# A change to a kernel

A Trainium2 kernel in Tile for eight cores. Each change is traced through the code before it is run; then its result is given, and at the end why.

## The inputs

From the reference program:

~~~python
D_MODEL = 2048
BATCH = 1
SEQ = 256
DEPTH = 2
N_EVEN = (DEPTH + 1) // 2
N_ODD = DEPTH // 2
DN_ALPHA = (2.0 * DEPTH) ** 0.25
DN_BETA = (8.0 * DEPTH) ** -0.25
LN_EPS = 1e-5
CS_BLOCK = 128
POOL_WIDTH = D_MODEL // 2
POOL_WINDOWS = (2, 4, 8, 16)
POOL_GROUPS = len(POOL_WINDOWS)
POOL_GROUP_DIM = POOL_WIDTH // POOL_GROUPS
SB_HEADS = 8
SB_HEAD_DIM = (D_MODEL - POOL_WIDTH) // SB_HEADS
SB_WIDTH = SB_HEADS * SB_HEAD_DIM
SB_BLOCK = 128
EVEN_IN = POOL_WIDTH + 3 * SB_WIDTH
EVEN_MIX = POOL_WIDTH + SB_WIDTH
SGU_WIDTH = D_MODEL
SGU_GROUPS = 8
SGU_GROUP_DIM = SGU_WIDTH // SGU_GROUPS
SGU_CHUNK = 128
ODD_IN = 2 * SGU_WIDTH
FFN_DIM = 5632
N_EXPERTS = 8
TOP_K = 2
EXPERT_DIM = 1408
kernel_name = 'hybrid_pool_stickbreak_sgu_moe_deepnorm'
_first_inputs = setup_float32
_narrow_inputs = setup_float32
~~~

The reference program's inputs, by name, type and shape, before any split over the cores:

~~~text
x: bfloat16 [1, 256, 2048]
even_w_in: bfloat16 [1, 2048, 4096]
even_pool_w: bfloat16 [1, 4, 256, 256]
even_pool_scale: bfloat16 [1, 1024]
even_w_out: bfloat16 [1, 2048, 2048]
even_ln1_g: bfloat16 [1, 2048]
even_ln1_b: bfloat16 [1, 2048]
even_ffn_w_gu: bfloat16 [1, 2048, 11264]
even_ffn_w_down: bfloat16 [1, 5632, 2048]
even_ln2_g: bfloat16 [1, 2048]
even_ln2_b: bfloat16 [1, 2048]
odd_w_in: bfloat16 [1, 2048, 4096]
odd_sgu_ln_g: bfloat16 [1, 2048]
odd_sgu_ln_b: bfloat16 [1, 2048]
odd_sgu_w: bfloat16 [1, 8, 128, 128]
odd_sgu_b: bfloat16 [1, 8, 128]
odd_w_out: bfloat16 [1, 2048, 2048]
odd_ln1_g: bfloat16 [1, 2048]
odd_ln1_b: bfloat16 [1, 2048]
odd_router: bfloat16 [1, 2048, 8]
odd_moe_w_gu: bfloat16 [1, 8, 2048, 2816]
odd_moe_w_down: bfloat16 [1, 8, 1408, 2048]
odd_ln2_g: bfloat16 [1, 2048]
odd_ln2_b: bfloat16 [1, 2048]
~~~

## The kernel

This version passes the check below. Parts that the changes do not touch are left out, as marked.

~~~python
import math
import numpy as np
from concourse import mybir
import concourse.bass as bass
BF = mybir.dt.bfloat16
F32 = mybir.dt.float32
I32 = mybir.dt.int32
ACT = mybir.ActivationFunctionType
ALU = mybir.AluOpType
AX = mybir.AxisListType
G8 = [list(range(8))]
ALPHA = 4.0 ** 0.25
EPS = 1e-5
NEG = -30000.0
A8 = ("core_a", "core_b", "hbm")
def input_shard_spec():
    return {
        "even_pool_w": (None, ("core_a", "core_b"), None, "hbm"),
        "even_pool_scale": (None, A8),
        "odd_sgu_ln_g": (None, A8),
        "odd_sgu_ln_b": (None, A8),
        "odd_sgu_w": (None, A8, None, None),
        "odd_sgu_b": (None, A8, None),
        "odd_moe_w_gu": (None, A8, None, None),
        "odd_moe_w_down": (None, A8, None, None),
    }
# ... lines 27 to 40 left out
def kernel(tc, ins, outs):
    nc = tc.nc
    V, S, P, T = nc.vector, nc.scalar, nc.gpsimd, nc.tensor
# ... lines 44 to 58 left out
    def WA(name, n, off):
        return wa.tile([128, 16, n], BF, name=name, offset=off)
    def WB(name):
        return wb.tile([128, 2048], BF, name=name, tag="wb")
    SYNC, NOSYNC = mybir.DependencyClass.Sync, mybir.DependencyClass.NoSync
    def after(i, j, cls=NOSYNC):
        tc.add_manual_dep(i.ins, j.ins.name, mybir.DependencyInfo(cls, mybir.DependencyReason.DATA), reason="order")
    chain, pend = [], []
    DEPTH = 3.1
    hold = {"md"}
    def wload(us, out, in_, key=None):
        pend.append((us, out, in_, key))
# ... lines 71 to 89 left out
    def loads(us, ev=None):
        while us > 0 and pend and pend[0][3] not in hold:
            u = emit(ev)
            us -= u
            if u:
                ev = None
    def need(key):
        while any(p[3] == key for p in pend):
            emit()
# ... lines 99 to 118 left out
    band = cpool.tile([128, 2, 256], BF, name="band")
    nc.sync.dma_start(out=band[:], in_=band_d[bass.ds(pid, 1)].rearrange("a p h t -> (a p) h t"))
    poolw = cpool.tile([128, 2, 128], BF, name="poolw")
    nc.sync.dma_start(out=poolw[:], in_=ins["even_pool_w"][0, 0].rearrange("(j p) d -> p j d", p=128))
    prow = cpool.tile([1, 128], BF, name="prow")
    nc.sync.dma_start(out=prow[0:1, :], in_=ins["even_pool_scale"][0:1, :])
    ident = cpool.tile([128, 128], BF, name="ident")
    sel = cpool.tile([128, 16], BF, name="sel")
    trile = cpool.tile([128, 128], BF, name="trile")
    trilt = cpool.tile([128, 128], BF, name="trilt")
    ones_b = cpool.tile([128, 128], BF, name="ones_b")
    tri_ge = cpool.tile([128, 128], F32, name="tri_ge")
    ones = cpool.tile([128, 128], F32, name="ones")
    amask = ap_.tile([128, 384], F32, name="amask", tag="recv0")
    meanm = cpool.tile([128, 128], F32, name="meanm")
    iota = cpool.tile([128, 256], F32, name="iota")
    id32 = cpool.tile([128, 32], F32, name="id32")
    cboth = cpool.tile([128, 2], F32, name="cboth")
    V.memset(ones_b[:], 1.0)
    P.affine_select(out=ident[:], in_=ones_b[:], pattern=[[-1, 128]], compare_op=ALU.is_equal, fill=0.0, base=0, channel_multiplier=1)
# ... lines 139 to 144 left out
        P.affine_select(out=amask[:, o:o + 128], in_=amask[:, o:o + 128], pattern=[[1, 128]], compare_op=ALU.is_gt, fill=NEG, base=0, channel_multiplier=-1)
    P.affine_select(out=tri_ge[:], in_=ones[:], pattern=[[-1, 128]], compare_op=ALU.is_ge, fill=0.0, base=0, channel_multiplier=1)
    P.tensor_copy(out=id32[:], in_=ident[:, 0:32])
    P.affine_select(out=trile[:], in_=ones_b[:], pattern=[[1, 128]], compare_op=ALU.is_ge, fill=0.0, base=0, channel_multiplier=-1)
    P.affine_select(out=trilt[:], in_=ones_b[:], pattern=[[1, 128]], compare_op=ALU.is_gt, fill=0.0, base=0, channel_multiplier=-1)
# ... lines 150 to 153 left out
    vrow1 = cpool.tile([32, 128], BF, name="vrow1")
    vrow2 = cpool.tile([96, 128], BF, name="vrow2")
    lnk = ("even_ln1", "even_ln2", "odd_ln1", "odd_ln2")
    brow = ap_.tile([128, 256], BF, name="brow", tag="brow")
    brz = ap_.tile([128, 512], BF, name="brz", tag="brz")
# ... lines 159 to 168 left out
    FJ = [(o, slice(64 if o == 256 else 0, 128)) for o in (0, 128, 256, 320, 448, 576)]
    lazy = {}
    def lz(key, mk, idx):
        def f():
            if key not in lazy:
                lazy[key] = mk()
            return idx(lazy[key])
        return f
# ... lines 177 to 182 left out
    oh = cpool.tile([128, 8], F32, name="oh")
    wload(.1, oh[:], oh_d[bass.ds(pid, 1)].rearrange("a p e -> (a p) e"), "sm")
    rw = cpool.tile([128, 16, 8], BF, name="rw")
    mkrw = lambda: ap_.tile([16, 1024], BF, name="rwr", tag="hc1")
    wload(.1, lz("rwr", mkrw, lambda t: t[:]), ins["odd_router"][0].rearrange("(c p) e -> c (p e)", p=128), "sm")
    sg = cpool.tile([128, 256], BF, name="sg")
    sb_ = cpool.tile([128, 256], BF, name="sb_")
    wload(.2, sg[:], ins["odd_sgu_ln_g"][0:1, :].broadcast_to([128, 256]), "sm")
    wload(.2, sb_[:], ins["odd_sgu_ln_b"][0:1, :].broadcast_to([128, 256]), "sm")
    sbs2 = cpool.tile([1, 2, 128], BF, name="sbs2")
    for j in range(2):
        wload(.1, sbs2[:, j, :], ins["odd_sgu_b"][0, 0:1, :], "sm")
    sw = cpool.tile([128, 128], BF, name="sw")
    wload(.2, sw[:], ins["odd_sgu_w"][0, 0], "sm")
    mkbl = lambda: ap_.tile([8, 768], BF, name="bl", tag="oneg")
# ... lines 198 to 204 left out
    def wodo_load(j):
        wload(1.59, lz(f"wodo{j}", lambda j=j: WB(f"wodo{j}"), lambda t: t[:]), ins["odd_w_out"][0, bass.ds(pid * 256 + j * 128, 128), :], f"odo{j}")
    wodo_load(0)
    MG = [(0, 256, 45056, 53248), (256, 256, 61440, 69632), (512, 256, 0, 8192), (1024, 384, 77824, 32768), (768, 256, 16384, 24576)]
# ... lines 209 to 216 left out
    MJ = [(f0, f0 // 128 + k, k) for f0, n, _, _ in MG for k in range(n // 128)]
# ... lines 218 to 232 left out
    def evac(out, in_):
        flip[0] ^= 1
        if flip[0]:
            return V.tensor_copy(out=out, in_=in_)
        return S.activation(out, in_, ACT.Copy)
    epst = cpool.tile([128, 1], F32, name="epst")
    V.memset(epst[:], EPS)
    nhalf = cpool.tile([128, 1], F32, name="nhalf")
    V.memset(nhalf[:], -0.5)
    one_c = cpool.tile([128, 1], F32, name="one_c")
    V.memset(one_c[:], 1.0)
    one1 = cpool.tile([1, 1], F32, name="one1")
    V.memset(one1[:], 1.0)
    LNEXP, SILU, GELU = "natural_log_exp_and_others", "silu_and_others", "gelu_apprx_tanh_and_others"
    def preload(name, prev=None, sync=None):
        i = S.preload_act_table_set(name)
        if prev is not None:
            after(i, prev)
        if sync is not None:
            after(i, sync, SYNC)
        return i
    def ready_after(cc, rdy):
        if rdy is not None:
            for sg_ in cc.barrier_signals:
                tc.add_manual_dep(sg_, rdy.ins.name, mybir.DependencyInfo(NOSYNC, mybir.DependencyReason.DATA), reason="order")
    def exchange(h, dst, src, rdy=None, **kw):
        with tc.collective(replica_groups=G8, shared_outs=[dst], sems=1, stream=f"s{h}") as cc:
            ready_after(cc, rdy)
            cc.remote_dma_broadcast_einops(dst, src, remote_sem=cc.sems[0], **kw)
            trig = cc.last_trigger
            cc.wait_inc(cc.sems[0], 16, acquire=[dst])
        return trig
    def rs(h, part, recv, rdy=None):
        return exchange(h, recv, part, rdy, rearrange="R (S a) f -> S (R a) f", sizes={"a": 16})
    def ag(h, dst, src, rdy=None):
        return exchange(h, dst, src, rdy, repeat="R p f -> S p R f")
    def bc_tok(ap):
        return ap.unsqueeze(1).broadcast_to([128, 16, 16])
    def bc_ch(ap):
        return ap.unsqueeze(2).broadcast_to([128, 16, 16])
    def bc2(ap, n):
        return ap.unsqueeze(1).broadcast_to([128, 16, n])
    def stats(xr, sq, nm, n, wide=False, st=None):
        if st is None:
            st = ap_.tile([128, 4 * n if wide else 2 * n], F32, name=f"st{nm}", tag=f"st{nm[1:]}w" if wide else f"st{nm[1:]}")
        for s_, t in enumerate((xr, sq)):
            if wide:
                o = st[:].rearrange("p (s h b a) -> p s h b a", s=2, b=2, a=16)[:, s_, :, 0, :]
                V.tensor_reduce(out=o, in_=t.rearrange("p c (h a) -> p h a c", a=16), axis=AX.X, op=ALU.add)
            else:
                V.tensor_reduce(out=st[:, s_ * n:(s_ + 1) * n], in_=t.rearrange("p c a -> p a c"), axis=AX.X, op=ALU.add)
        return st
    pstz = {}
    def colstats(st, xr, nm, n, dep=None, wide=False, add=None, pre=None):
        pst = psm.tile([128, n + 4], F32, name=f"pst{nm}", tag="sm")
        pstz[nm] = pst
        rows = 128 if wide else n
        if wide:
            H = n // 16
# ... lines 292 to 310 left out
        k = ap_.tile([128, 8], F32, name=f"ks{nm}", tag=f"ks{nm[1:]}")
# ... lines 312 to 320 left out
    def run(gen):
        while True:
            try:
                next(gen)
            except StopIteration as e:
                return e.value
    class Norm:
        def __init__(self, nm, lk, own_in, own_out):
            self.nm, self.lk, self.own_in, self.own = nm, lk, own_in, own_out
            self.hall = [None, None]
            self.hook = None
            self.mid = None
            self.gk, self.bk = vt[:, 32 * lk:32 * lk + 16], vt[:, 32 * lk + 16:32 * lk + 32]
        def front(self, h, recv, wide=False):
            nm = f"{self.nm}{h}"
            xr = ap_.tile([128, 16, 16], F32, name=f"xr{nm}", tag=f"xr{h}")
            sq = ap_.tile([128, 16, 16], F32, name=f"sq{nm}", tag=f"sq{h}")
            px = psm.tile([128, 16, 16], F32, name=f"px{nm}", tag="sm")
# ... lines 339 to 347 left out
        def replicate(self, h, rc):
            return self.repl2(h, self.repl1(h, rc))
        def repl1(self, h, rc):
            dg = ap_.tile([16, 16], F32, name=f"dg{self.nm}{h}", tag=f"dg{h}")
            V.tensor_scalar(out=dg[:], in0=id32[0:16, 0:16], scalar1=rc, scalar2=None, op0=ALU.mult)
            return dg
        def repl2(self, h, dg):
            pr = psm.tile([128, 16], F32, name=f"pr{self.nm}{h}", tag="sm")
            T.matmul(pr[:], lhsT=ones[0:16, :], rhs=dg[:], start=True, stop=True)
            return pr
        def dmajor(self, h, recv, quota, dep=None):
# ... lines 359 to 361 left out
            hall = ap_.tile([128, 8, 16, 16], BF, name=f"hall{nm}{h}", tag=f"hall{h}")
# ... lines 363 to 372 left out
            obf = ap_.tile([128, 16, 16], BF, name=f"obf{nm}{h}", tag=f"obf{h}")
# ... lines 374 to 384 left out
        def routed(self, h, recv, quota, dep=None, rdy=None):
# ... lines 386 to 389 left out
            def opn():
                all_ = ap_.tile([128, 2064], BF, name=f"htm{nm}{h}", tag=f"hall{h}")
                cm = tc.collective(replica_groups=G8, shared_outs=[all_[:]], sems=1, stream=f"s{h}")
                return all_, cm, cm.__enter__()
            k, rc, ve = yield from colstats(st, xr[:], f"{nm}{h}", 16, dep, True, pre=(lambda: cx.append(opn())) if h else None)
            xb = ap_.tile([128, 4, 2, 2, 16], BF, name=f"xb{nm}{h}", tag=f"obf{h}")
# ... lines 396 to 402 left out
            pl = psm.tile([16, 8], F32, name=f"pl{h}", tag="sm")
            for c in range(16):
                T.matmul(pl[:], lhsT=xb[:, c // 4, c % 2, c // 2 % 2, :], rhs=rw[:, c, :], start=c == 0, stop=c == 15)
            pf = psm.tile([128, 256], F32, name=f"pf{nm}{h}", tag="sm")
# ... lines 407 to 409 left out
            tm = ap_.tile([128, 256], BF, name=f"tm{nm}{h}", tag=f"m{h}")
            lg = ap_.tile([16, 40], F32, name=f"lg{h}")
# ... lines 412 to 423 left out
            gt = ap_.tile([16, 8], F32, name=f"gt8{h}")
# ... lines 425 to 447 left out
    xT = [ap_.tile([128, 16, 128], BF, name=f"xT{h}", tag=f"hc{h}") for h in range(2)]
    for h, xt in enumerate((xt0, xt1)):
        for b in range(2):
            pt = pbig.tile([128, 8, 128], BF, name=f"pt{h}{b}", tag="big")
# ... lines 452 to 456 left out
    qk = ap_.tile([128, 2, 256], BF, name="qk", tag="u0")
    pqs = [[(psm if j else pmm).tile([128, 128], F32, name=f"pq{j}{h}", tag="sm" if j else "mm") for h in range(2)] for j in range(2)]
# ... lines 459 to 466 left out
    zz = psm.tile([128, 384], F32, name="zz", tag="sm")
    T.matmul(zz[:, 0:256], lhsT=qk[:, 1, 0:128], rhs=qk[:, 0, :], start=True, stop=True)
    T.matmul(zz[:, 256:384], lhsT=qk[:, 1, 128:256], rhs=qk[:, 0, 128:256], start=True, stop=True)
    zs = ap_.tile([128, 384], F32, name="zs", tag="g0")
    V.scalar_tensor_tensor(out=zs[:], in0=zz[:], scalar=1.0 / math.sqrt(128.0), in1=amask, op0=ALU.mult, op1=ALU.add)
    sp = ap_.tile([128, 384], F32, name="sp", tag="g1")
    ex = ap_.tile([128, 384], F32, name="ex", tag="oneg")
    S.activation(ex[:], zs[:], ACT.Abs)
    S.activation(ex[:], ex[:], ACT.Exp, scale=-1.0)
    S.activation(ex[:], ex[:], ACT.Ln, bias=one_c[:])
    pvs = [pbig.tile([128, 128], F32, name=f"pv{h}", tag="big") for h in range(2)]
    for c in range(16):
        w = wqk[c // 4][:, c % 4, :]
        for h in range(2):
            T.matmul(pvs[h][:], lhsT=xT[h][:, c, :], rhs=w[:, 256:384], start=c == 0, stop=c == 15)
    V.scalar_tensor_tensor(out=sp[:], in0=zs[:], scalar=0.0, in1=ex[:], op0=ALU.max, op1=ALU.add)
    pp = ap_.tile([128, 2, 256], BF, name="pp", tag="u1")
    ppp = [pbig.tile([128, 256], F32, name=f"ppp{h}", tag="big") for h in range(2)]
    def pool_proj(b, h):
        for c in range(8):
            T.matmul(ppp[h][:], lhsT=xT[h][:, b * 8 + c, :], rhs=wp[b][:, c, :], start=b + c == 0, stop=b + c == 8)
    pool_proj(0, 0)
    ss = psm.tile([128, 384], F32, name="ss", tag="sm")
# ... lines 490 to 493 left out
    vv = ap_.tile([128, 2, 128], BF, name="vv", tag="x1")
    for h in range(2):
        V.tensor_copy(out=vv[:, h, :], in_=pvs[h][:])
    V.tensor_tensor(out=zs[:], in0=zs[:], in1=ss[:], op=ALU.subtract)
    aa = ap_.tile([128, 384], BF, name="aa", tag="x0")
    ilast = S.activation(aa[:], zs[:], ACT.Exp)
    pool_proj(0, 1)
    pool_proj(1, 0)
    pool_proj(1, 1)
    psc = psm.tile([128, 2], BF, name="psc", tag="sm")
    T.transpose(psc[:, 0:1], prow[0:1, :], ident[0:1, 0:1])
    sc = cpool.tile([128, 1], F32, name="sc")
    V.tensor_copy(out=sc[:], in_=psc[:, 0:1])
    mixT = ap_.tile([128, 2, 256], BF, name="mixT", tag="m1")
    pov = pmm.tile([128, 256], F32, name="pov", tag="mm")
# ... lines 509 to 514 left out
    dT = ap_.tile([128, 2, 256], BF, name="dT", tag="m0")
    for j in range(2):
        pd = psm.tile([128, 256], F32, name=f"pd{j}", tag="sm")
# ... lines 518 to 524 left out
    own = ap_.tile([128, 2, 16, 16], F32, name="own")
    for h in range(2):
        P.tensor_copy(out=own[:, h], in_=xT[h][:, :, bass.ds(ppid * 16, 16)])
    py = pmm.tile([128, 256], F32, name="py", tag="mm")
    for j in range(2):
        T.matmul(py[:], lhsT=poolw[:, j, :], rhs=dT[:, j, :], start=j == 0, stop=j == 1)
    vt = cpool.tile([128, 128], F32, name="vt")
    vtb = cpool.tile([128, 16, 16], BF, name="vtb")
    def vecs(a, n, row):
        pvt = psm.tile([128, n], BF, name=f"pvt{a}", tag="sm")
        T.transpose(pvt[:], row[:], ident[0:n, 0:n])
        V.tensor_copy(out=vt[:, a:a + n], in_=pvt[:])
    V.tensor_scalar(out=mixT[:, 1, :], in0=py[:], scalar1=sc[:], scalar2=None, op0=ALU.mult)
    rst, sent = {}, {}
    def out_proj(h, lhs_list, rhs_list, nm, quota, hook=None, mid=None, act=False):
        part = ap_.tile([128, 2064], BF, name=f"part{nm}{h}", tag=f"part{h}")
        n = len(lhs_list)
        pb = [pbig.tile([128, 512], F32, name=f"pb{nm}{h}{q}", tag="big") for q in range(4)]
# ... lines 543 to 555 left out
        recv = ap_.tile([128, 2048], BF, name=f"recv{nm}{h}", tag=f"recv{h}")
# ... lines 557 to 564 left out
    ownB = ap_.tile([128, 2, 16, 16], F32, name="ownB")
# ... lines 566 to 571 left out
    def warm(n, mm=False, rhs=None, sm=False):
        pw_ = (psm if sm else pmm if mm else pbig).tile([128, 512], F32, name="pwarm", tag="sm" if sm else "mm" if mm else "big")
        for _ in range(n):
            T.matmul(pw_[:], lhsT=ident, rhs=lazy["wodd0"][:, 0:512] if rhs is None else rhs, start=True, stop=True)
    def nx(g, n=1):
        for _ in range(n):
            next(g)
# ... lines 579 to 588 left out
    actT = ap_.tile([128, 11, 256], BF, name="actT", tag="actT")
    def gu(h, j, hook=None, mid=None, split=False):
        o, ps = FJ[j]
        pg = pmm.tile([128, 2, 128], F32, name=f"pgf{h}{j}", tag="mm")
        sl = ap_.tile([128, 128], F32, name=f"slf{h}{j}", tag=f"u{j % 2}")
# ... lines 594 to 609 left out
        def post():
            V.tensor_tensor(out=actT[ps, j, h * 128:(h + 1) * 128], in0=sl[ps, :], in1=up, op=ALU.mult)
            return isl
        return post if split else post()
    def fdown(h, hook=None, mid=None):
        need("fd")
        return out_proj(h, [actT[ps, j, h * 128:(h + 1) * 128] for j, (_, ps) in enumerate(FJ)], [lazy[f"fd{j}"][ps] for j, (_, ps) in enumerate(FJ)], "b", (7.1, 4.7)[h], hook, mid)
    def wou(c):
        return lazy[f"wodd{c // 4}"][:, (c % 4) * 512:(c % 4) * 512 + 512]
    pus, vgs, balls, uTs, evg = {}, {}, {}, {}, {}
    def sgu_copy(h, qs=range(4), hc=None):
        hc = hc or ap_.tile([128, 16, 128], BF, name=f"hc{h}", tag=f"hc{h}")
        for q in qs:
            o = hc[:, 4 * q:4 * q + 4].rearrange("p c (r a) -> p c r a", a=16)
            i = nb.hall[h][:, :, 4 * q:4 * q + 4].rearrange("p r c a -> p c r a")
            if h and q > 1:
                S.activation(o, i, ACT.Copy)
            else:
                V.tensor_copy(out=o, in_=i)
        return hc
    def sgu_u(h, j):
        if j == 0:
            pus[h] = pmm.tile([128, 2, 128], F32, name=f"pu{h}", tag="mm")
        for c in range(16):
            T.matmul(pus[h][:, j, :], lhsT=wou(c)[:, j * 128:(j + 1) * 128], rhs=nb.hall[h][:, :, c, :], start=c == 0, stop=c == 15)
        if j == 1:
            uTs[h] = ap_.tile([128, 2, 128], F32, name=f"uT{h}", tag=f"u{h}")
            i = S.activation(uTs[h][:], pus[h][:], ACT.Gelu_apprx_tanh)
            after(i, pre)
            return i
    def sgu_v(h, hc):
        pvv = pmm.tile([128, 256], F32, name=f"pvv{h}", tag="mm")
        for c in range(16):
            T.matmul(pvv[:], lhsT=hc[:, c, :], rhs=wou(c)[:, 256:512], start=c == 0, stop=c == 15)
        vg = ap_.tile([128, 256], F32, name=f"vg{h}", tag=f"g{h}")
        evg[h] = S.activation(vg[:], pvv[:], ACT.Gelu_apprx_tanh)
        after(evg[h], pre)
        vgs[h] = vg
    def sgu_v2(h, rdy=None):
        vg = vgs[h]
        bst = ap_.tile([128, 6], F32, name=f"bst{h}")
        ib = V.bn_stats(out=bst[:], in_=vg[:])
        ball = ap_.tile([128, 8, 6], F32, name=f"ball{h}")
        ibs = ag(h, ball[:], bst[:], rdy)
        loads((3.9, 1.1)[h], ib if h else evg[h])
        P.tensor_tensor(out=vg[:], in0=vg[:], in1=sg[:], op=ALU.mult)
        balls[h] = ball
        return ibs
    mvs = {}
    def sgu_mixa(h):
        ball = balls[h]
        vg = vgs[h]
        mv = ap_.tile([128, 2], F32, name=f"mv{h}")
        V.bn_aggr(out=mv[:], in_=ball[:].rearrange("p r f -> p (r f)"))
        rst2 = ap_.tile([128, 2], F32, name=f"rst2{h}")
        V.tensor_scalar(out=rst2[:, 0:1], in0=mv[:, 1:2], scalar1=EPS, scalar2=None, op0=ALU.add)
        ip = P.tensor_tensor(out=rst2[:, 0:1], in0=rst2[:, 0:1], in1=nhalf[:], op=ALU.pow)
        V.tensor_scalar(out=rst2[:, 1:2], in0=mv[:, 0:1], scalar1=-1.0, scalar2=None, op0=ALU.mult)
        mvs[h] = vg, rst2
        return ip
    def sgu_mixv(h):
        vg, rst2 = mvs[h]
        d = ap_.tile([128, 256], F32, name=f"cc{h}", tag=f"m{h}")
        V.scalar_tensor_tensor(out=d[:], in0=sg[:], scalar=rst2[:, 1:2], in1=vg[:], op0=ALU.mult, op1=ALU.add)
        vln = ap_.tile([128, 256], BF, name=f"vln{h}", tag=f"vln{h}")
        V.scalar_tensor_tensor(out=vln[:], in0=d[:], scalar=rst2[:, 0:1], in1=sb_[:], op0=ALU.mult, op1=ALU.add)
        return vln
    def sgu_mixp(h, vln):
        pm = psm.tile([128, 2, 128], F32, name=f"pm{h}", tag="sm")
        T.matmul(pm[:], lhsT=ones_b[0:1, :], rhs=sbs2[:].rearrange("p j t -> p (j t)"), start=True, stop=False)
        for j in range(2):
            T.matmul(pm[:, j, :], lhsT=vln[:, j * 128:(j + 1) * 128], rhs=wT[:], start=False, stop=j == 1)
        return pm
    def sgu_mixc(h, pm):
        uT = uTs[h]
        mx = ap_.tile([128, 2, 128], BF, name=f"mx{h}", tag=f"x{h}")
        V.tensor_tensor(out=mx[:], in0=pm[:], in1=uT[:], op=ALU.mult)
        return mx
    def sgu_out(h, mx, hook=None, mid=None, act=False):
        return out_proj(h, [mx[:, j, :] for j in range(2)], [lazy["wodo0"], lazy["wodo1"]], "c", (0.8, 9.5)[h], hook, mid, act)
# ... lines 690 to 695 left out
    s84 = ap_.tile([8, 256], BF, name="s84", tag="m1")
    s8, s4 = s84[:, 0:128], s84[0:4, 128:256]
    P.tensor_copy(out=s8.rearrange("p (r a) -> p r a", r=8), in_=ident[0:8, 0:8].unsqueeze(2).broadcast_to([8, 8, 16]))
    for h in range(2):
        P.tensor_copy(out=s4[:, h * 64:h * 64 + 64].rearrange("p (r a) -> p r a", r=4), in_=ident[0:4, 0:4].unsqueeze(2).broadcast_to([4, 4, 16]))
# ... lines 701 to 703 left out
    P.tensor_copy(out=vtb[:], in_=bc_ch(vt[:, 80:96]))
# ... lines 705 to 715 left out
    cnt0 = ap_.tile([128, 1], F32, name="cntz")
    gates = []
    R = {}
    def route(h):
        htm = nn.hall[h]
        jk = ap_.tile([128, 8], F32, name=f"jk{h}")
        gt = ap_.tile([128, 1], F32, name=f"gt{h}")
        V.tensor_tensor(out=jk[:], in0=htm[:, 2048:2064].bitcast(F32), in1=oh[:], op=ALU.mult)
        V.tensor_reduce(out=gt[:], in_=jk[:], axis=AX.X, op=ALU.add)
        mkb = ap_.tile([128, 1], BF, name=f"mkb{h}")
        mk = ap_.tile([128, 1], F32, name=f"mk{h}")
        V.tensor_scalar(out=mkb[:], in0=gt[:], scalar1=0.0, scalar2=None, op0=ALU.is_gt)
        V.tensor_scalar(out=mk[:], in0=gt[:], scalar1=0.0, scalar2=None, op0=ALU.is_gt)
        R["mk", h] = (htm, gt, mkb, mk)
    def route2(h):
        htm, gt, mkb, mk = R["mk", h]
        pp_ = psm.tile([128, 2], F32, name=f"ppos{h}", tag="sm")
        T.matmul(pp_[:, 0:1], lhsT=trilt, rhs=mkb[:], start=True, stop=True)
        T.matmul(pp_[:, 1:2], lhsT=ones_b, rhs=mkb[:], start=True, stop=True)
        R["pp", h] = pp_
    def route3(h):
        htm, gt, mkb, mk = R["mk", h]
        pp_ = R["pp", h]
        pos = ap_.tile([128, 2], F32, name=f"pos{h}")
        V.tensor_copy(out=pos[:], in_=pp_[:])
        cnt = ap_.tile([1, 4], I32, name=f"cnt{h}")
        cn = ap_.tile([1, 1], I32, name=f"cn{h}")
        V.tensor_scalar(out=cn[:], in0=pos[0:1, 1:2], scalar1=48.0, scalar2=None, op0=ALU.max)
        R["cn", h] = cn
        onel = ap_.tile([128, 128], BF, name=f"onel{h}", tag=f"x{h}")
# ... lines 746 to 750 left out
        else:
            c2 = ap_.tile([1, 1], F32, name="c2")
# ... lines 753 to 759 left out
    def mid0():
        sgu_v(0, hc)
        sgu_v2(0)
# ... lines 763 to 765 left out
    pw = psm.tile([128, 128], BF, name="pw", tag="sm")
    T.transpose(pw[:], sw[:], ident)
    wT = ap_.tile([128, 128], BF, name="wT")
# ... lines 769 to 773 left out
    pbr = pmm.tile([128, 256], F32, name="pbr", tag="mm")
    T.matmul(pbr[:], lhsT=s8, rhs=lazy["bl"][:, 0:256], start=True, stop=True)
    S.activation(brow[:], pbr[:], ACT.Copy)
    pbz = pmm.tile([128, 512], F32, name="pbz", tag="mm")
# ... lines 778 to 780 left out
    actT = ap_.tile([128, 11, 256], BF, name="actT2", tag="actT")
# ... lines 782 to 787 left out
    prw = psm.tile([128, 8, 16], BF, name="prw", tag="sm")
# ... lines 789 to 799 left out
    pbw = psm.tile([16, 8], F32, name="pbw", tag="sm")
# ... lines 801 to 805 left out
    bw = cpool.tile([16, 8], F32, name="bw")
# ... lines 807 to 822 left out
    pgm = [pmm.tile([128, 2, 128], F32, name=f"pgm{j}", tag="mm") for j in range(2)]
    sls = [ap_.tile([128, 128], F32, name=f"slm{j}") for j in range(2)]
# ... lines 825 to 833 left out
    def gather(h):
        htm, gt, mk, pos, cnt, onel = R[h]
        hg = ap_.tile([128, 16, 128], BF, name=f"hg{h}", tag=f"hc{h}")
        regs, wide = {}, {}
        def load(nm, eng):
            n = eng.value_load(R["cn", h][0:1, 0:1], min_val=48, max_val=128)
            if nm != "V":
                regs[nm] = eng.shape_register(h)
                eng.move_shape([regs[nm]], [[(1, n)]])
            if nm != "T":
                wide[nm] = eng.shape_register(3 + h)
                eng.move_shape([wide[nm]], [[(1, n), (128, 4)]])
        load("S", S)
        load("V", V)
        for q in range(4):
            pgt = pbig.tile([128, 4, 128], F32, name=f"pgt{h}{q}", tag="big")
            for k in range(4):
                c = q * 4 + k
                T.matmul(pgt[:, k, :], lhsT=htm[:, c * 128:(c + 1) * 128], rhs=onel[:], start=True, stop=True)
            o = hg[:, q * 4:q * 4 + 4, :]
            if (q == 3 if h else q % 2):
                V.tensor_copy(out=o.shape_from_register(wide["V"]), in_=pgt[:].shape_from_register(wide["V"]))
            else:
                S.activation(o.shape_from_register(wide["S"]), pgt[:].shape_from_register(wide["S"]), ACT.Copy)
        load("T", T)
        R["hg", h], R["regs", h] = hg, regs
    def onehots(h):
        htm, gt, mk, pos, cnt, onel = R[h]
        if h == 0:
            V.tensor_scalar(out=oneg[:, 0, :], in0=iota, scalar1=pos[:, 0:1], scalar2=mk[:], op0=ALU.is_equal, op1=ALU.mult)
        else:
            V.tensor_tensor(out=pos[:, 0:1], in0=pos[:, 0:1], in1=cnt0[:], op=ALU.add)
            V.tensor_scalar(out=oneg[:, 1, :], in0=iota, scalar1=pos[:, 0:1], scalar2=mk[:], op0=ALU.is_equal, op1=ALU.mult)
            bregs = {}
            for nm, eng in (("T", T), ("S", S), ("V", V)):
                n = eng.value_load(cnt[0:1, 1:2], min_val=1, max_val=512)
                r0 = eng.shape_register(2)
                eng.move_shape([r0], [[(1, n)]])
                bregs[nm] = r0
            R["bregs"] = bregs
    def onehotsT(h):
        pot = psm.tile([128, 2, 128], BF, name=f"pot{h}", tag="sm")
        for b in range(2):
            T.transpose(pot[:, b, :], oneg[:, h, b * 128:(b + 1) * 128], ident)
        V.tensor_copy(out=ohT[:, :, h, :], in_=pot[:])
    def mgu_mm(h, t):
        f0, j, kk = MJ[t]
        need(f"mgu{f0}")
        pg, hg, regs = pgm[(h + t) % 2], R["hg", h], R["regs", h]
        for u in range(2):
            for c in range(16):
                T.matmul(pg[:, u, :].shape_from_register(regs["T"]), lhsT=lazy[f"mgu{f0}_{u}"][:, c, kk * 128:(kk + 1) * 128],
                         rhs=hg[:, c, :].shape_from_register(regs["T"]), start=c == 0, stop=c == 15)
    def mgu_post(h, t):
        f0, j, kk = MJ[t]
        pg, regs = pgm[(h + t) % 2], R["regs", h]
        sl = sls[(h + t) % 2]
        isl = S.activation(sl[:].shape_from_register(regs["S"]), pg[:, 0, :].shape_from_register(regs["S"]), ACT.Silu)
        after(isl, pre)
        o = actT[:, j, 0:128] if h == 0 else actT[:, j, bass.ds(R["off"], 128)]
        V.tensor_tensor(out=o, in0=sl[:], in1=pg[:, 1, :], op=ALU.mult)
    def mgu_block(h, t):
        mgu_mm(h, t)
        mgu_post(h, t)
    oneg = ap_.tile([128, 2, 256], BF, name="oneg", tag="oneg")
    ohT = ap_.tile([128, 2, 2, 128], BF, name="ohT", tag="ohT")
    gather(0)
    mgu_block(0, 0)
    next(lc0)
    mgu_mm(0, 1)
    next(lc1)
    mgu_post(0, 1)
    next(lc1)
    mgu_mm(0, 2)
    next(lc1)
    mgu_post(0, 2)
    mgu_mm(0, 3)
    next(lc1)
    mgu_post(0, 3)
    mgu_mm(0, 4)
    next(lc1)
    mgu_post(0, 4)
    mgu_block(0, 5)
    next(lc1)
    for t in range(6, 9):
        mgu_block(0, t)
    mgu_mm(0, 9)
    mgu_mm(0, 10)
    route(1)
    mgu_post(0, 9)
    route2(1)
    warm(3, rhs=lazy["mgu0_0"][:, 0:2, :].rearrange("p c f -> p (c f)"))
    route3(1)
    mgu_post(0, 10)
    gather(1)
    mgu_block(1, 0)
    next(lc1)
    onehots(0)
    mgu_block(1, 1)
    next(lc0)
    onehots(1)
    bregs = R["bregs"]
    mgu_block(1, 2)
    next(lc1)
    onehotsT(0)
    mgu_block(1, 3)
    next(lc0)
    onehotsT(1)
    mgu_block(1, 4)
    next(lc1)
    y1 = ap_.tile([128, 2048], BF, name="y1", tag="hall1")
    im = P.memset(y1[:], 0.0)
    for t in range(5, 11):
        mgu_block(1, t)
    y0 = ap_.tile([128, 2048], BF, name="y0", tag="hall0")
    rB, sB, vB = bregs["T"], bregs["S"], bregs["V"]
    parts = [ap_.tile([128, 2064], BF, name=f"partd{h}", tag=f"part{h}") for h in range(2)]
    recvs = [ap_.tile([128, 2048], BF, name=f"recvd{h}", tag=f"recv{h}") for h in range(2)]
    need("md")
    md = [lazy[f"md{j}"] for j in range(11)]
    def down(q, mid=None, late=None):
        cs = slice(q * 512, (q + 1) * 512)
        pd0 = pbig.tile([128, 512], F32, name=f"pd0{q}", tag="big")
        for i in range(11):
            T.matmul(pd0[:], lhsT=actT[:, i, 0:128], rhs=md[i][:, cs], start=i == 0, stop=i == 10)
            if i == 4 and mid:
                mid()
            if i == 9 and late:
                late()
        S.activation(y0[:, cs], pd0[:], ACT.Copy)
        pd1 = pbig.tile([128, 512], F32, name=f"pd1{q}", tag="big")
        for i in range(11):
            T.matmul(pd1[:].shape_from_register(rB), lhsT=actT[:, i, 128:256], rhs=md[i][:, cs].shape_from_register(rB), start=i == 0, stop=i == 10)
        if q < 3:
            V.tensor_copy(out=y1[:, cs].shape_from_register(vB), in_=pd1[:].shape_from_register(vB))
        else:
            S.activation(y1[:, cs].shape_from_register(sB), pd1[:].shape_from_register(sB), ACT.Copy)
    def scatter(q):
        cs = slice(q * 512, (q + 1) * 512)
        for h in range(2):
            pb = (pmm if h else psm).tile([128, 512], F32, name=f"pbs{h}{q}", tag="mm" if h else "sm")
            T.matmul(pb[:], lhsT=ohT[:, 0, h, :], rhs=y0[:, cs], start=True, stop=False)
            T.matmul(pb[:].shape_from_register(rB), lhsT=ohT[:, 1, h, :], rhs=y1[:, cs].shape_from_register(rB), start=False, stop=True)
            if h:
                V.tensor_scalar(out=parts[h][:, cs], in0=pb[:], scalar1=gates[h][:], scalar2=None, op0=ALU.mult)
            else:
                S.activation(parts[h][:, cs], pb[:], ACT.Copy, scale=gates[h][:])
        if q:
            ds = slice((q - 1) * 512 if q == 1 else q * 512, (q + 1) * 512)
            for h in range(2):
                rs(h, parts[h][:, ds], recvs[h][:, ds], im)
    gk = vt[:, 96:112]
    xr = ap_.tile([128, 16, 32], F32, name="xrz", tag="hc0")
    sq = ap_.tile([128, 16, 32], F32, name="sqz", tag="hc1")
    ZG = [(0, 8), (8, 12), (12, 16)]
    sts = []
    def zx(g):
        c0, c1 = ZG[g]
        px = psm.tile([128, c1 - c0, 2, 16], F32, name=f"pxz{g}", tag="sm")
        for h in range(2):
            for c in range(c0, c1):
                T.matmul(px[:, c - c0, h, :], lhsT=recvs[h][:, c * 128:(c + 1) * 128], rhs=sel, start=True, stop=True)
        for h in range(2):
            V.scalar_tensor_tensor(out=xr[:, c0:c1, h * 16:(h + 1) * 16], in0=ownB[:, h, c0:c1], scalar=ALPHA, in1=px[:, :, h, :], op0=ALU.mult, op1=ALU.add)
    xb = ap_.tile([128, 2, 2, 4, 2, 16], BF, name="xbz", tag="actT")
    gkx = ap_.tile([128, 2, 4, 2, 16], BF, name="gkx", tag="gkx")
    grz = ap_.tile([128, 512], BF, name="grz", tag="grz")
    for qq in range(2):
        P.tensor_copy(out=gkx[:, qq].rearrange("p k b a -> p b k a"), in_=gk[:, qq * 8:qq * 8 + 8].rearrange("p (b k) -> p b k", b=2).unsqueeze(3).broadcast_to([128, 2, 4, 16]))
    def zs(g):
        sl = slice(*ZG[g])
        S.activation(sq[:, sl], xr[:, sl], ACT.Square)
        st = ap_.tile([128, 2, 2, 2, 16], F32, name=f"stz{g}", tag=f"z{g}w")
        V.tensor_reduce(out=st[:, 0, :, 0, :], in_=xr[:, sl].rearrange("p c (h a) -> p h a c", a=16), axis=AX.X, op=ALU.add)
        V.tensor_reduce(out=st[:, 1, :, 0, :], in_=sq[:, sl].rearrange("p c (h a) -> p h a c", a=16), axis=AX.X, op=ALU.add)
        V.tensor_copy(out=st[:, :, :, 1, :], in_=st[:, :, :, 0, :])
        sts.append(st)
    def zb(g, eng=V):
        c0, c1 = ZG[g]
        for h in range(2):
            for b in range((c1 - c0) // 4):
                eng.tensor_tensor(out=xb[:, h, c0 // 8, :, b if g == 0 else g - 1, :], in0=xr[:, c0 + 4 * b:c0 + 4 * b + 4, h * 16:(h + 1) * 16],
                                in1=gk[:, c0 + 4 * b:c0 + 4 * b + 4].unsqueeze(2).broadcast_to([128, 4, 16]), op=ALU.mult)
    def flip(dst, src):
        for c in range(4):
            T.matmul(dst[:, c * 128:(c + 1) * 128], lhsT=src[:, c].rearrange("p b a -> p (b a)"), rhs=ident, start=True, stop=True)
    pstl = []
    def zm(g):
        st = sts[g]
        if not g:
            pstl.append(pmm.tile([128, 36], F32, name="pstz", tag="mm"))
        pst = pstl[0]
        for q in range(4):
            h = q // 2
            T.matmul(pst[32 * q:32 * q + 32, 32:34], lhsT=st[:, 0, h].rearrange("p b a -> p (b a)"), rhs=cboth, start=g == 0, stop=False)
            T.matmul(pst[32 * q:32 * q + 32, 34:35], lhsT=st[:, 1, h].rearrange("p b a -> p (b a)"), rhs=cneg, start=False, stop=g == 2)
    def zwarm(n):
        warm(n, rhs=md[0][:, 0:512])
    down(0)
    for q in range(1, 4):
        down(q, lambda: scatter(q - 1), None)
    zx(0)
    scatter(3)
    zs(0)
    zb(0, P)
    zx(1)
    zs(1)
    zm(0)
    pgz = pbig.tile([128, 512], F32, name="pgz", tag="big")
    for q in range(4):
        flip(pgz[32 * q:32 * q + 32], gkx[:, q % 2])
    S.activation(grz[:], pgz[:], ACT.Copy)
    zb(1, P)
    zwarm(5)
    zm(1)
    zx(2)
    zs(2)
    zb(2)
    pf = pbig.tile([128, 512], F32, name="pfz", tag="big")
    for h in range(2):
        flip(pf[64 * h:64 * h + 32], xb[:, h, 0])
    zwarm(3)
    zm(2)
    for h in range(2):
        flip(pf[64 * h + 32:64 * h + 64], xb[:, h, 1])
    pst = pstl[0]
    k = ap_.tile([128, 8], F32, name="kszz", tag="kszz")
    rc = k[:, 5:6]
    e = ap_.tile([128, 512], F32, name="ez", tag="part0")
    tm = ap_.tile([128, 512], BF, name="tmz", tag="m0")
    V.tensor_copy(out=k[:, 0:3], in_=pst[:, 32:35])
    V.scalar_tensor_tensor(out=k[:, 3:4], in0=k[:, 0:1], scalar=k[:, 1:2], in1=epst[:], op0=ALU.mult, op1=ALU.add)
    V.tensor_scalar(out=k[:, 4:5], in0=k[:, 2:3], scalar1=k[:, 3:4], scalar2=EPS, op0=ALU.add, op1=ALU.max)
    P.tensor_tensor(out=rc, in0=k[:, 4:5], in1=nhalf[:], op=ALU.pow)
    V.scalar_tensor_tensor(out=e[:], in0=grz[:], scalar=k[:, 0:1], in1=pf[:], op0=ALU.mult, op1=ALU.add)
    V.scalar_tensor_tensor(out=tm[:], in0=e[:], scalar=rc, in1=brz[:], op0=ALU.mult, op1=ALU.add)
    for h in range(2):
        og = ap_.tile([128, 2048], BF, name=f"og{h}", tag=f"hall{h}")
        with tc.collective(replica_groups=G8, shared_outs=[og[:]], sems=1, stream=f"s{h}") as cc:
            n = 0
            n += cc.remote_dma_broadcast_einops(og[:].rearrange("p (q f) -> p q f", q=4), tm[64 * h:64 * h + 64, :].rearrange_multi_partition("(q a) f -> q a f", q=4), remote_sem=cc.sems[0], repeat="R q a f -> S (R a) q f")
            cc.wait_inc(cc.sems[0], n, acquire=[og[:]])
        (nc.scalar if h else nc.sync).dma_start(out=outs[0][0, h * 128:(h + 1) * 128, :], in_=og[:])
    es.close()
~~~

## The check

Each version is built for the chip and then run in the instruction-level simulator with its race detector on. The run must end, and the outputs must be finite and agree with the reference within bounds. A version can fail by a data race, a semaphore race, a deadlock, NaN or inf, wrong values, a read of memory that it has not written, or a refusal by the build. The simulator fills memory that was never written with NaN and refuses most reads of bytes that still belong to an earlier tile. Tile gives a tile its slot at its first write; tiles of one tag take their slots in the order in which the code first writes them, while other ready work may be reordered; a deadlock over slots is found when the kernel is built.

## Change 1, to the kernel above

~~~diff
--- before.py
+++ after.py
@@ -1034,21 +1034,21 @@
         down(q, lambda: scatter(q - 1), None)
     zx(0)
     scatter(3)
-    zs(0)
-    zb(0, P)
     zx(1)
-    zs(1)
-    zm(0)
     pgz = pbig.tile([128, 512], F32, name="pgz", tag="big")
     for q in range(4):
         flip(pgz[32 * q:32 * q + 32], gkx[:, q % 2])
+    zs(0)
+    zb(0, P)
+    zs(1)
+    zb(1, P)
     S.activation(grz[:], pgz[:], ACT.Copy)
-    zb(1, P)
-    zwarm(5)
+    zwarm(6)
+    zm(0)
+    zwarm(3)
+    zx(2)
     zm(1)
-    zx(2)
     zs(2)
-    zb(2)
     pf = pbig.tile([128, 512], F32, name="pfz", tag="big")
     for h in range(2):
         flip(pf[64 * h:64 * h + 32], xb[:, h, 0])
~~~

### Trace

1. The diff has one hunk, in the final norm after `scatter(3)`.
   - `zs(0)` and `zb(0, P)` move below `zx(1)` and the `pgz` flips (tiles `sq`, `stz0`, `xb`).
   - `zs(1)` and `zb(1, P)` move to just before `S.activation(grz[:], pgz[:], ACT.Copy)`.
   - `zm(0)` moves below that copy, behind `zwarm(6)`, which replaces `zwarm(5)`. A `zwarm(3)` follows it (tag "big").
   - `zx(2)` (tag "sm") moves ahead of `zm(1)`.
   - The line `zb(2)` is removed and no line replaces it.

2. `zx(1)` now comes directly after `scatter(3)`. It reads columns 8 to 11 of `recvs[h]`, that is 1024:1536, which the q=2 exchange delivers. It writes `xr[:, 8:12]`. `zs(0)` still follows `zx(0)`, which writes `xr[:, 0:8]`, and `zs(1)` follows `zx(1)`. The producers still precede their readers.

3. Could the moved "big" tiles block each other? `pgz` is first written by the flips and last read by `S.activation(grz[:], pgz[:], ACT.Copy)`. That copy is written before `zwarm(6)` and needs only `pgz`, while `gkx` comes from `P.tensor_copy`. The scalar queue holds `Square` for `zs(0)` and `zs(1)` ahead of it, and those need `xr` only, so neither waits on `grz`. Next come `pwarm`, a second `pwarm` and `pfz`, each waiting at most on earlier readers. No cycle appears.

4. "sm" and "mm" tiles: `pxz0`, the scatter's `pbs0` and `pxz1` keep their first-write order, then `pxz2`. Each px is read by the two `V.scalar_tensor_tensor` calls of its own `zx`. `zx(2)` before `zm(1)` does not tie in `pstz`, which is of tag "mm" and is first written in `zm(0)`, after the readers of `pbs1` were issued. This closes.

5. Does the accumulation into `pstz` keep its flags? `zm(0)` still precedes `zm(1)` and `zm(2)`. In each 32-row quadrant `start=g == 0` falls on the 32:34 matmul of g=0 only. The column-34 matmul finds a clear bit and overwrites, and later ones add. The Trainium skill's PSUM page has `first_mm` clear a bank by quadrant, so the four quadrants stay independent. The `zwarm` matmuls write other tiles, which never share a live bank with this one. The flags are sound.

6. Engine legality: `zb(0, P)` and `zb(1, P)` read `xr` and `gk` (a slice of `vt`), both SBUF, and write `xb`, also SBUF. No PSUM operand reaches GpSimd. The two calls write disjoint parts of `xb`.

7. Who writes all of `xb`, shape [128, 2, 2, 4, 2, 16]? The write is `out=xb[:, h, c0 // 8, :, b if g == 0 else g - 1, :]`.
   - g=0: c0=0, c1=8, b=0 and 1, giving third index 0 with both pair slots.
   - g=1: c0=8, c1=12, b=0 only, giving third index 1, slot 0.
   - g=2: c0=12, c1=16, b=0 only, giving third index 1, slot 1.
   
   With `zb(2)` gone, `xb[:, h, 1, :, 1, :]` has no writer for either h. That is 2 × 4 × 16 = 128 elements, 256 bytes in each partition.

8. Is that region read? `flip(pf[64 * h + 32:64 * h + 64], xb[:, h, 1])` runs `lhsT=src[:, c].rearrange("p b a -> p (b a)")` for c = 0 to 3. Each lhsT takes b = 0 and 1, thus 32 columns, of which columns 16 to 31 are the missing slot. For h=0, c=0 the read covers `xb[:, 0, 1, 0, 1, :]`, never written. The first flip pair, on `xb[:, h, 0]`, is fully covered by g=0.

9. Could another line fill it? `xb` is the tile `xbz` of tag "actT", and its only printed writers are the `zb` calls. `zs(2)` writes `sq` and `stz2` only. The slot was used earlier by `actT2`, whose bytes remain there after its release. The flip therefore reads bytes still belonging to an earlier tile, or NaN if those bytes were never written. `pf` would carry them into `e`, `tm` and the output.

10. Ranking: the unwritten half of `xb[:, h, 1]` is certain on every schedule, since the write is absent rather than late. The reordering itself shows no race or deadlock in steps 2 to 6. The refusal comes at the second pair of flips, before any output value could be compared. The forecast is a read of memory not written by this tile.

Verdict before the run: it reads memory that it has not written, or goes out of bounds (chance of passing: 3 in 100).

### Result

The version read memory that it had not written, or went out of bounds.

~~~text
concourse.bass_interp.WorkerFailure: Worker process crashed during simulation: 1 (exit code 1), 2 (exit code 1), 3 (exit code 1), 4 (exit code 1), 5 (exit code 1), 6 (exit code 1), 7 (exit code 1), 8 (exit code 1)
Worker 1 raised RuntimeError: Attempt to read data for sbuf tensor xbz_2828 (id: 227) accessed memory that's potentially conflicting with
- actT2_1330 (line 781, id: 138)
(The other workers' errors are in this exception's `raised`, and on stderr.)
~~~

## Trying a fix

Steps 7 to 9 found this fault: `xbz_2828` is `xb`, read by the second pair of flips in the slot that the removed `zb(2)` filled, where bytes of `actT2_1330` remain. A repair has to supply that write after `zx(2)` and before those flips.

~~~diff
--- before.py
+++ after.py
@@ -1050,4 +1050,5 @@
     zm(1)
     zs(2)
+    zb(2)
     pf = pbig.tile([128, 512], F32, name="pfz", tag="big")
     for h in range(2):
~~~

`zb(2)` writes `xb[:, h, 1, :, 1, :]` for both h from `xr[:, 12:16]`, which `zx(2)` has written, so the three calls cover the whole tile before the last flips read it. It takes no new slot or PSUM. The remaining risk is a second fault in the reordered lines, such as a slot cycle over the extra `pwarm` or the earlier `pxz2`; the printed order shows none, so passing is likely. Chance of passing: 94 in 100.

The patched version passed the check.

The run confirms that the restored `zb(2)` cures the fault in the build and the simulator; the patched version was not run on a chip. The moved `zs`, `zb(1, P)`, `zm` and `zx(2)` lines and both `zwarm` calls stay, and only the removal of `zb(2)` is taken back. Right after `zx(2)` would be another place for it, since it needs `xr` and `gk` alone; no run tried that.

## Why change 1 failed

The deciding rule comes from the check: most reads of bytes that still belong to an earlier tile are refused, these flips' matmul reads of `xb` among them, whatever the schedule. Before the change, `zb(2)` protected these lines: with `zb(0, P)` and `zb(1, P)` it covered the whole tile ahead of the flips.

A chip would be harmed too (not run): the code gives `pf` the leftover bytes in place of the scaled 128-channel chunks 12 to 15, and `pf` goes through `e` and `tm` to the output.

The trace in hindsight. The forecast was right. Steps 7 and 8 decided it: the count of `xb` writers per group, and the flip that still reads both slots. Step 9 named the earlier owner, and the message confirms it; its alternative, "or NaN if those bytes were never written", is settled in favour of the earlier tile. The message names no instruction, but in the printed code only the flips read `xb`, and the first pair reads only what `zb(0, P)` wrote, so the reader is in the second pair. Step 3 says too little where it has the `Square` calls need `xr` only: they also write `sq`, of tag "hc1", and so may wait for the last readers of the earlier tile `hg1`. Those matmuls are written before `zs(0)`, so the step's conclusion stands.

The doubts over the moved "big", "sm" and "mm" tiles in steps 3 and 4 are settled for the build and the simulator: the patched version keeps the whole reordering and adds only `zb(2)`. Step 5's account of the `pstz` flags fits that pass as well. The pools, with their memory and number of slots, are opened in left-out lines.

To carry over. When a reordering moves a family of per-group calls that together fill one tile, list each group's slice after the change and compare the union with what the readers take; a call dropped in the move leaves a slice unwritten, and its bytes are those of an earlier tile in that memory or, if never written, NaN in the simulator.
